# A change to a kernel

A Trainium2 kernel in Tile. Each change is traced through the code before it is run; then its result is given, and at the end why.

## The inputs

From the reference program:

~~~python
D_MODEL = 2048
BATCH = 1
SEQ = 256
DEPTH = 1
DEC_BATCH = 8
DEC_SEQ = 8
PAST_LEN = 2048
PAGE_SIZE = 128
D_MIX = D_MODEL
D_A = D_MIX // 2
A_HEADS = 8
A_EXPAND = 128
A_VDIM = D_A // A_HEADS
FORGET_DIM = A_HEADS * A_EXPAND
C_CONV = D_MIX - D_A
CONV_W = 31
CHUNK = 64
D_FF = 5632
MEM_LEN = 256
XA_HEADS = 4
XA_HDIM = 128
XA_DIM = XA_HEADS * XA_HDIM
D_IN = 2 * FORGET_DIM + 2 * D_A + 2 * C_CONV
EPS = 1e-6
FFN_RES = 0.5
kernel_name = 'hymba_hgrn2_conformer_macaron_step'
_drawn_inputs = setup_inputs
def setup_inputs(seed: int = 0) -> dict:
    key = jax.random.key(seed)
    ks = iter(jax.random.split(key, 48))
    def nrm(shape, scale):
        return scale * jax.random.normal(next(ks), shape, jnp.float32)
    def gain(shape):
        return 1.0 + nrm(shape, 0.05)
    return {
        'x_prompt': nrm((BATCH, SEQ, D_MODEL), 1.0),
        'x_sample': nrm((DEC_BATCH, DEC_SEQ, D_MODEL), 1.0),
        'mem_prompt': nrm((BATCH, MEM_LEN, D_MODEL), 1.0),
        'state_hgrn': nrm((DEPTH, DEC_BATCH, A_HEADS, A_EXPAND, A_VDIM), 0.1),
        'state_conv': nrm((DEPTH, DEC_BATCH, CONV_W - 1, C_CONV), 0.5),
        'cache_mem_k': nrm((DEPTH, DEC_BATCH, MEM_LEN, XA_HEADS, XA_HDIM), 1.0),
        'cache_mem_v': nrm((DEPTH, DEC_BATCH, MEM_LEN, XA_HEADS, XA_HDIM), 1.0),
        'norm_ffn1': gain((DEPTH, D_MODEL)),
        'ffn1_w_gate': nrm((DEPTH, D_MODEL, D_FF), D_MODEL ** -0.5),
        'ffn1_w_up': nrm((DEPTH, D_MODEL, D_FF), D_MODEL ** -0.5),
        'ffn1_w_down': nrm((DEPTH, D_FF, D_MODEL), D_FF ** -0.5),
        'norm_mix': gain((DEPTH, D_MODEL)),
        'w_in': nrm((DEPTH, D_MODEL, D_IN), D_MODEL ** -0.5),
        'hgrn_lb': nrm((DEPTH + 1, FORGET_DIM), 0.5),
        'hgrn_gnorm': gain((DEPTH, A_VDIM)),
        'conv_w': nrm((DEPTH, CONV_W, C_CONV), CONV_W ** -0.5),
        'conv_b': nrm((DEPTH, C_CONV), 0.02),
        'conv_ln_g': gain((DEPTH, C_CONV)),
        'conv_ln_b': nrm((DEPTH, C_CONV), 0.02),
        'w_out': nrm((DEPTH, D_MIX, D_MODEL), D_MIX ** -0.5),
        'norm_xattn': gain((DEPTH, D_MODEL)),
        'norm_mem': gain((DEPTH, D_MODEL)),
        'xattn_wq': nrm((DEPTH, D_MODEL, XA_DIM), D_MODEL ** -0.5),
        'xattn_wk': nrm((DEPTH, D_MODEL, XA_DIM), D_MODEL ** -0.5),
        'xattn_wv': nrm((DEPTH, D_MODEL, XA_DIM), D_MODEL ** -0.5),
        'xattn_wo': nrm((DEPTH, XA_DIM, D_MODEL), XA_DIM ** -0.5),
        'norm_ffn2': gain((DEPTH, D_MODEL)),
        'ffn2_w_gate': nrm((DEPTH, D_MODEL, D_FF), D_MODEL ** -0.5),
        'ffn2_w_up': nrm((DEPTH, D_MODEL, D_FF), D_MODEL ** -0.5),
        'ffn2_w_down': nrm((DEPTH, D_FF, D_MODEL), D_FF ** -0.5),
        'norm_final': gain((D_MODEL,)),
    }
def setup_inputs(seed=0):
    import zlib
    import numpy as np
    out = dict(_drawn_inputs(seed))
    spreads = {}
    factors = {'hgrn_gnorm': 3.158,
     'conv_b': 3.677,
     'conv_ln_b': 7.799,
     'norm_xattn': 8.0,
     'norm_ffn2': 3.359}
    for name, (base, spread) in spreads.items():
        noise = np.random.default_rng([zlib.crc32(name.encode()), seed]).standard_normal(out[name].shape)
        drawn = base * np.exp(spread * noise) if base else spread * noise
        out[name] = __import__('jax').numpy.asarray(drawn.astype(out[name].dtype))
    for name, factor in factors.items():
        out[name] = (out[name] * factor).astype(out[name].dtype)
    return out
~~~

## The kernel

This version passes the check below.

~~~python
import contextlib
import dataclasses
import numpy as np
import concourse.bacc as bacc
import concourse.bass as bass
import concourse.tile as tile
from concourse import bass_utils, mybir
F32 = mybir.dt.float32
F32R = mybir.dt.float32r
U8 = mybir.dt.uint8
AF = mybir.ActivationFunctionType
ALU = mybir.AluOpType
AX = mybir.AxisListType
P = 128
DM = 2048
KT = DM // P
FF = 5632
FT = FF // P
NP = 256
NS = 64
T = NP + NS
NSEQ = 8
TS = 8
NH = 8
NC = 8
TAPS = 31
PAD = TAPS - 1
USEQ = PAD + TS
UW = PAD + NP + NSEQ * USEQ
XH = 4
MEM = 256
XCUTS = ((0, 1), (1, 2), (2, 4), (4, 6), (6, 8), (8, 12), (12, 16))
HEAD = 5
EPS = 1e-6
PARTS = [8, 8, 8, 8, 8, 4]
LEVELS = [(0, T), (1, T), (2, T), (4, T), (8, NP), (16, NP), (32, NP)]
V_NORM = {"ffn1": 0, "mix": 16, "xattn": 32, "mem": 48, "ffn2": 64, "final": 80}
V_LB = 96
V_GN = 112
V_CB = 113
V_LG = 121
V_LBIAS = 129
V_CW = 137
V_TOT = V_CW + TAPS * NC
G_TOT = 2 * 3 * FT + 8 + 48 + 16 + 4 + 4
CRATE = 1.65
def mixer_order():
    convs = [("c", i) for i in range(NC)]
    heads = [("h", i) for i in range(NH)]
    return convs[:1] + [p for pair in zip(convs[1:], heads) for p in pair] + heads[-1:]
def restride(ap, offset, dims):
    base = ap.ap
    return dataclasses.replace(ap, offset=ap.offset + offset, ap=[list(base[0])] + [list(d) for d in dims])
def hymba(tc, A, O):
    nc = tc.nc
    count = [0]
    def tl(pool, shape, dt, tag, bufs):
        count[0] += 1
        return pool.tile(shape, dt, tag=tag, name=f"{tag}_{count[0]}", bufs=bufs)
    def after(ins, first):
        tc.add_manual_dep(
            ins.ins,
            first.ins.name,
            mybir.DependencyInfo(mybir.DependencyClass.NoSync, mybir.DependencyReason.DATA),
            reason="accumulation",
        )
    with (
        tc.tile_pool(name="const", bufs=1) as cp,
        tc.tile_pool(name="main", bufs=1) as mp,
        tc.tile_pool(name="psum", bufs=1, space=bass.MemoryType.PSUM) as pp,
    ):
        def phase(name):
            return tc.tile_pool(name=name, bufs=1, reuse_waits="tile")
        def acc():
            return tl(pp, [P, 512], F32, "acc", 4)
        def sm():
            return tl(pp, [P, 512], F32, "sm", 4)
        vec = cp.tile([P, V_TOT], F32, name="vec")
        x0 = cp.tile([P, KT + T], F32, name="x0")
        xparts = [x0[:, KT:].unsqueeze(1)]
        for k0, k1 in XCUTS[1:]:
            xparts.append(cp.tile([P, k1 - k0, T], F32, name=f"x{k0}"))
        xs = [xp[:, k - k0, :] for (k0, k1), xp in zip(XCUTS, xparts) for k in range(k0, k1)]
        ones = cp.tile([P, P], F32, name="ones")
        ident = cp.tile([P, P], F32, name="ident")
        eps = cp.tile([P, 1], F32, name="eps")
        msk = cp.tile([P, len(LEVELS), T], U8, name="msk")
        vmask = cp.tile([P, NSEQ], F32, name="vmask")
        sel = cp.tile([P, NS], F32, name="sel")
        at = [cp.tile([P, T], F32, name=f"at{i}") for i in range(2)]
        lb = cp.tile([P, NH], F32, name="lb")
        oml = cp.tile([P, NH], F32, name="oml")
        noml = cp.tile([P, NH], F32, name="noml")
        kT = cp.tile([P, XH, MEM], F32, name="kT")
        vM = cp.tile([P, 2, 512], F32, name="vM")
        rmem = cp.tile([P, MEM], F32, name="rmem")
        def norm(name, k):
            c = V_NORM[name] + k
            return vec[:, c : c + 1]
        def split(hi, lo, src):
            nc.scalar.copy(hi, src)
            nc.vector.tensor_tensor(lo, src, hi.bitcast(F32), ALU.subtract)
        def pair(tag, w=T):
            return (tl(mp, [P, w], F32R, tag + "h", 16), tl(mp, [P, w], F32R, tag + "l", 17 if tag == "h" else 16))
        fetched = [0]
        units = []
        upos = [0]
        ahead = [4]
        def load(cuts=(0, 1024)):
            raw = tl(mp, [P, 1024], F32, "raw", 3)
            g, u = divmod(fetched[0], 2)
            for a, b in zip(cuts, cuts[1:]):
                nc.sync.dma_start(raw[:, a:b], A["w"][g, :, u * 1024 + a : u * 1024 + b])
            fetched[0] += 1
            return raw
        def halves():
            units.append((tl(mp, [P, 1024], F32R, "whi", 4), tl(mp, [P, 1024], F32R, "wlo", 4)))
            return units[-1]
        early = []
        def fetch():
            with tc.high_priority():
                raw = early.pop(0) if early else load()
                split(*halves(), raw)
        def unit():
            while len(units) < 2 * G_TOT and len(units) < upos[0] + ahead[0]:
                fetch()
            u = units[upos[0]]
            units[upos[0]] = None
            upos[0] += 1
            return u
        queues = []
        def pump():
            for q in queues:
                q["due"] = q.get("due", 0) + q["rate"]
                while q["due"] >= 1:
                    q["due"] -= 1
                    while q["jobs"]:
                        try:
                            next(q["jobs"][0])
                            break
                        except StopIteration:
                            q["jobs"].pop(0)
        def drain():
            while any(q["jobs"] for q in queues):
                pump()
            queues.clear()
        mms = [0]
        pace = [4]
        def tick(n):
            mms[0] += n
            if mms[0] >= pace[0]:
                mms[0] -= pace[0]
                pump()
        def mm3(out, w, kk, xh, xl, first, last):
            hi = w[0][:, kk * P : (kk + 1) * P]
            lo = w[1][:, kk * P : (kk + 1) * P]
            nc.tensor.matmul(out, hi, xh, start=first, stop=False)
            nc.tensor.matmul(out, hi, xl, start=False, stop=False)
            nc.tensor.matmul(out, lo, xh, start=False, stop=last)
            tick(1)
        def strip(xg, ps, between=None):
            for half in range(2):
                if half and between is not None:
                    between()
                w = unit()
                for kk in range(8):
                    k = half * 8 + kk
                    mm3(ps, w, kk, *xg[k], k == 0, k == KT - 1)
        def root(r, ps, n):
            v = tl(mp, [P, r.shape[-1]], F32, "sq", 2)
            a = sm()[:, : r.shape[-1]]
            nc.scalar.activation(r, ps, AF.Sqrt, bias=eps, scale=1.0 / n)
            nc.scalar.activation(v, ps, AF.Identity, bias=eps, scale=1.0 / n)
            nc.vector.reciprocal(r, r)
            nc.scalar.activation(a, r, AF.Square)
            nc.vector.scalar_tensor_tensor(a, v, -0.5, a, ALU.mult, ALU.mult)
            nc.vector.scalar_tensor_tensor(r, a, 1.5, r, ALU.add, ALU.mult)
        class Stat:
            def __init__(self, tail=False):
                self.n = 0
                self.tail = tail
            def add(self, x):
                if self.n == 0:
                    self.total = tl(mp, [P, T], F32, "ssq", 1)
                    nc.scalar.activation(self.total, x, AF.Square)
                else:
                    s = tl(mp, [P, T], F32, "sq", 2)
                    nc.scalar.activation(s, x, AF.Square)
                    if self.n < KT - 1 or not self.tail:
                        nc.gpsimd.tensor_tensor(self.total, self.total, s, ALU.add)
                    else:
                        self.last = s
                self.n += 1
            def rstd(self):
                ps = sm()
                nc.tensor.matmul(ps[:, :T], ones, self.total, start=True, stop=not self.tail)
                if self.tail:
                    nc.tensor.matmul(ps[:, :T], ones, self.last, start=False, stop=True)
                r = tl(mp, [P, T], F32, "r", 1)
                root(r, ps[:, :T], DM)
                return r
        def scaled_split(k, name, gain=None):
            h, l = pair("xg")
            gain = norm(name, k) if gain is None else gain
            nc.scalar.activation(h, xs[k], AF.Copy, scale=gain)
            nc.vector.scalar_tensor_tensor(l, xs[k], gain, h.bitcast(F32), ALU.mult, ALU.subtract)
            return h, l
        def ffn(pool, xg, root_of, done, setup=None, head=None, close=None):
            def gate(pg, r):
                t = tl(pool, [P, T], F32, "fa", 2)
                nc.vector.tensor_tensor(t, pg[:, :T], r, ALU.mult)
                nc.scalar.activation(t, t, AF.Silu)
                nc.vector.tensor_tensor(t, t, r, ALU.mult)
                return t
            def up(pu, t):
                hp = pair("h")
                h = tl(pool, [P, T], F32, "fb", 2)
                nc.vector.tensor_tensor(h, pu[:, :T], t, ALU.mult)
                split(*hp, h)
                return hp
            for pi, np_ in enumerate(PARTS):
                last_part = pi == len(PARTS) - 1
                hs = []
                if pi == 0 and head is not None:
                    r, strips_ = head(xg)
                    for pg, pu in strips_:
                        t = gate(pg, r)
                        if pu is None:
                            pu = acc()
                            strip(xg, pu[:, :T])
                        hs.append(up(pu, t))
                while len(hs) < np_:
                    if last_part and close is not None:
                        close(len(hs))
                    pg = acc()
                    strip(xg, pg[:, :T])
                    if pi == 0 and not hs:
                        r = root_of()
                    t = gate(pg, r)
                    pu = acc()
                    strip(xg, pu[:, :T])
                    hs.append(up(pu, t))
                w = None
                if last_part and close is not None:
                    close(np_)
                for n in range(KT):
                    if n * np_ % 8 == 0:
                        w = unit()
                    ps = acc()
                    for kk in range(np_):
                        mm3(ps[:, :T], w, n * np_ % 8 + kk, *hs[kk], kk == 0, kk == np_ - 1)
                    nc.vector.scalar_tensor_tensor(xs[n], ps[:, :T], 0.5, xs[n], ALU.mult, ALU.add)
                    if last_part:
                        done(n)
                if pi == 0 and setup is not None:
                    setup(pool)
        def first_strips(xg):
            with tc.manual_schedule():
                nc.gpsimd.memset(ones, 1.0)
                nc.gpsimd.memset(eps, EPS)
                warm = sm()
                for _ in range(8):
                    nc.tensor.matmul(warm[:, :P], ones, ones, start=True, stop=True)
                table = cp.tile([P, 1], F32, name="table")
                nc.scalar.copy(table, eps)
                nc.sync.dma_start(x0, A["x"][:, : KT + T])
                def load_x(i, queue):
                    k0, k1 = XCUTS[i]
                    queue.dma_start(xparts[i].rearrange("p a b -> p (a b)"), A["x"][:, KT + k0 * T : KT + k1 * T])
                load_x(1, nc.scalar)
                nblocks = KT * HEAD
                raws = [load((0, 256, 1024)), load()]
                load_x(2, nc.sync)
                raws.append(load())
                parts = list(range(3, len(XCUTS)))
                sq = []
                def x_tile(k):
                    if k:
                        xg.append(scaled_split(k, "ffn1", x0[:, k : k + 1]))
                    else:
                        h, l = pair("xg")
                        gain = x0[:, :1]
                        nc.vector.tensor_scalar(h, xs[0], gain, None, ALU.mult)
                        nc.vector.scalar_tensor_tensor(l, xs[0], gain, h.bitcast(F32), ALU.mult, ALU.subtract)
                        xg.append((h, l))
                def square(k):
                    if k == 0:
                        sq.append(tl(mp, [P, T], F32, "ssq", 1))
                        nc.scalar.activation(sq[0], xs[0], AF.Square)
                    else:
                        q = tl(mp, [P, T], F32, "sq", 2)
                        nc.scalar.activation(q, xs[k], AF.Square)
                        nc.vector.tensor_tensor(sq[0], sq[0], q, ALU.add)
                def cast(u, a, b):
                    if a == 0:
                        halves()
                    hi, lo = units[u]
                    split(hi[:, a:b], lo[:, a:b], raws[u][:, a:b])
                    if b == 1024:
                        if fetched[0] < nblocks // 8 + 4:
                            raws.append(load())
                        if parts:
                            load_x(parts.pop(0), nc.sync)
                        if len(raws) == 8:
                            nc.sync.dma_start(vec, A["vec"])
                work = []
                for k in range(KT):
                    work.append((k * HEAD, 0, x_tile, (k,)))
                    if k > 2:
                        work.append((k * HEAD + 2, 2, square, (k - 3,)))
                work += [(nblocks - 8 + 2 * k, 2, square, (KT - 3 + k,)) for k in range(3)]
                for u in range(nblocks // 8 + 2):
                    step = 256 if u == 0 else 512 if u == 1 else 1024
                    for a in range(0, 1024, step):
                        work.append((u * 8 + a // P, 1, cast, (u, a, a + step)))
                work.sort(key=lambda z: z[:2])
                ps = [sm() for _ in range(2)] + [acc() for _ in range(HEAD - 2)]
                for i in range(nblocks):
                    while work and work[0][0] <= i + 8:
                        _, _, f, args = work.pop(0)
                        f(*args)
                    if i % 8 == 0:
                        w = units[upos[0]]
                        units[upos[0]] = None
                        upos[0] += 1
                    k = i // HEAD
                    mm3(ps[i % HEAD][:, :T], w, i % 8, *xg[k], k == 0, k == KT - 1)
                while work:
                    _, _, f, args = work.pop(0)
                    f(*args)
                early.extend(raws[len(units) :])
                tot = sm()
                nc.tensor.matmul(tot[:, :T], ones, sq[0], start=True, stop=True)
                r = tl(mp, [P, T], F32, "r", 1)
                root(r, tot[:, :T], DM)
            tc.no_sync_barrier()
            ps.append(None)
            return r, list(zip(ps[::2], ps[1::2]))
        mems = []
        def setup(fp):
            nc.sync.dma_start(ident, A["ident"])
            nc.sync.dma_start(vmask, A["vmask"])
            nc.sync.dma_start(sel, A["sel"])
            for i0 in range(0, len(LEVELS), 3):
                i1 = min(i0 + 3, len(LEVELS))
                t = tl(fp, [P, 3, T], F32, "t4k", 2)
                nc.sync.dma_start(t[:, : i1 - i0], A["msk"][:, i0:i1, :])
                nc.vector.tensor_copy(msk[:, i0:i1, :], t[:, : i1 - i0])
            nc.gpsimd.memset(at[0], 0.0)
            nc.gpsimd.memset(at[1], 0.0)
            l0 = vec[:, V_LB : V_LB + NH]
            l1 = vec[:, V_LB + NH : V_LB + 2 * NH]
            lmax = cp.tile([P, NH], F32, name="lmax")
            le0 = cp.tile([P, NH], F32, name="le0")
            le1 = cp.tile([P, NH], F32, name="le1")
            nc.vector.tensor_tensor(lmax, l0, l1, ALU.max)
            nc.vector.tensor_tensor(le0, l0, lmax, ALU.subtract)
            nc.vector.tensor_tensor(le1, l1, lmax, ALU.subtract)
            nc.scalar.activation(le0, le0, AF.Exp)
            nc.scalar.activation(le1, le1, AF.Exp)
            nc.vector.tensor_tensor(le1, le0, le1, ALU.add)
            nc.vector.reciprocal(le1, le1)
            nc.vector.tensor_tensor(lb, le0, le1, ALU.mult)
            nc.vector.tensor_scalar(oml, lb, -1.0, 1.0, ALU.mult, ALU.add)
            nc.vector.tensor_scalar(noml, lb, 1.0, None, ALU.subtract)
            mtot = tl(fp, [P, 1024], F32, "mtot", 1)
            for g in range(4):
                m = fp.tile([P, 4, MEM], F32, name=f"mem{g}")
                mems.append(m)
                flat = m.rearrange("p a b -> p (a b)")
                nc.sync.dma_start(flat, A["mem"][:, g, :])
                if g == 0:
                    nc.scalar.activation(mtot, flat, AF.Square)
                else:
                    s = tl(fp, [P, 1024], F32, "t4k", 2)
                    nc.scalar.activation(s, flat, AF.Square)
                    nc.gpsimd.tensor_tensor(mtot, mtot, s, ALU.add)
            nc.gpsimd.tensor_tensor(mtot[:, :512], mtot[:, :512], mtot[:, 512:], ALU.add)
            nc.gpsimd.tensor_tensor(mtot[:, :MEM], mtot[:, :MEM], mtot[:, MEM:512], ALU.add)
            ps = sm()
            nc.tensor.matmul(ps[:, :MEM], ones, mtot[:, :MEM], start=True, stop=True)
            root(rmem, ps[:, :MEM], DM)
        with phase("ffn1") as fp:
            stat1 = Stat(True)
            mpairs = []
            def mem_tiles(n):
                for k in range(len(mpairs), n):
                    mx = mems[k // 4][:, k % 4, :]
                    nc.vector.scalar_tensor_tensor(mx, mx, norm("mem", k), rmem, ALU.mult, ALU.mult)
                    mpairs.append(pair("h", MEM))
                    split(*mpairs[k], mx)
            order = contextlib.ExitStack()
            def close(n):
                if n == PARTS[-1]:
                    order.enter_context(tc.manual_schedule(engines={mybir.EngineType.PE}))
                else:
                    mem_tiles(3 * n)
            ffn(fp, [], None, lambda n: stat1.add(xs[n]), setup, first_strips, close)
            mem_tiles(KT)
            pv = [acc() for _ in range(4)]
            xg = []
            for k in range(KT):
                mh, ml = mpairs[k]
                w = unit()
                for mt in range(2):
                    a = slice(mt * P, (mt + 1) * P)
                    for i in range(2):
                        b = slice(i * 512, i * 512 + 512)
                        ps = pv[2 * i + mt]
                        nc.tensor.matmul(ps, mh[:, a], w[0][:, b], start=k == 0, stop=False)
                        nc.tensor.matmul(ps, mh[:, a], w[1][:, b], start=False, stop=False)
                        nc.tensor.matmul(ps, ml[:, a], w[0][:, b], start=False, stop=k == KT - 1)
                if k == 2:
                    r = stat1.rstd()
                    for n in range(KT):
                        t = tl(fp, [P, T], F32, "gt", 2)
                        nc.vector.scalar_tensor_tensor(t, xs[n], norm("mix", n), r, ALU.mult, ALU.mult)
                        hp = pair("xg")
                        split(*hp, t)
                        xg.append(hp)
            for mt in range(2):
                nc.scalar.copy(vM[:, mt, :], pv[mt])
            nc.sync.dma_start(O["mv"], vM)
            kM = tl(fp, [P, 2, 512], F32, "t4k", 2)
            for mt in range(2):
                nc.scalar.copy(kM[:, mt, :], pv[2 + mt])
            nc.sync.dma_start(O["mk"], kM)
            order.close()
        with phase("mixer") as wk:
            def tmp(tag, bufs=2, w=T):
                return tl(wk, [P, w], F32, tag, bufs)
            qpad = wk.tile([P, NSEQ, 32], F32, name="qpad")
            nc.gpsimd.memset(qpad, 0.0)
            dws = [None] * NC
            csum = []
            oc = [None] * KT
            def keys():
                for h in range(XH):
                    ps = sm()
                    for mt in range(2):
                        s = slice(mt * P, (mt + 1) * P)
                        nc.tensor.transpose(ps[:, s], kM[:, mt, h * P : (h + 1) * P], ident)
                    nc.scalar.copy(kT[:, h, :], ps[:, :MEM])
            def conv_in(c):
                u = tl(wk, [P, UW], F32, "u", 3)
                nc.gpsimd.memset(u[:, :PAD], 0.0)
                nc.sync.dma_start(u[:, PAD + NP :], A["conv"][c])
                pa, pb = acc(), acc()
                strip(xg, pa[:, :T])
                if c == 0:
                    keys()
                strip(xg, pb[:, :T])
                us = u[:, PAD + NP :].rearrange("p (s j) -> p s j", j=USEQ)
                sg = tmp("sg", 1)
                nc.scalar.activation(sg, pb[:, :T], AF.Sigmoid)
                nc.vector.tensor_tensor(u[:, PAD : PAD + NP], pa[:, :NP], sg[:, :NP], ALU.mult)
                nc.vector.tensor_tensor(
                    us[:, :, PAD:],
                    pa[:, NP:T].rearrange("p (s j) -> p s j", j=TS),
                    sg[:, NP:].rearrange("p (s j) -> p s j", j=TS),
                    ALU.mult,
                )
                nc.sync.dma_start(O["conv"][c], u[:, NP:])
                return u, us
            def conv_taps(c, u, us):
                dw = tl(mp, [P, T], F32, "hl", 17)
                ds = dw[:, NP:].rearrange("p (s j) -> p s j", j=TS)
                cb = vec[:, V_CB + c : V_CB + c + 1]
                c0 = V_CW + c * TAPS
                wide = restride(vec[:, c0 : c0 + TAPS], 0, [[0, 2], [0, TS], [1, TAPS]])
                for j in range(TAPS):
                    cw = vec[:, c0 + j : c0 + j + 1]
                    if j == 0:
                        nc.vector.tensor_scalar(dw[:, :NP], u[:, :NP], cw, cb, ALU.mult, ALU.add)
                    else:
                        nc.vector.scalar_tensor_tensor(dw[:, :NP], u[:, j : j + NP], cw, dw[:, :NP], ALU.mult, ALU.add)
                    if j % 8 == 7 or j == TAPS - 1:
                        g = j // 8
                        pr = tl(wk, [P, 2, TS, TAPS], F32, "taps", 1)
                        win = restride(us[:, 2 * g : 2 * g + 2, :], 0, [[USEQ, 2], [1, TS], [1, TAPS]])
                        nc.vector.tensor_tensor(pr, win, wide, ALU.mult)
                        yield
                        nc.vector.tensor_reduce(ds[:, 2 * g : 2 * g + 2, :], pr, AX.X, ALU.add)
                    yield
                nc.scalar.activation(dw[:, NP:], dw[:, NP:], AF.Identity, bias=cb)
                dws[c] = dw
                if c == 0:
                    csum.append(tmp("csum", 1))
                    nc.scalar.copy(csum[0], dw)
                else:
                    nc.vector.tensor_tensor(csum[0], csum[0], dw, ALU.add)
            def conv_norm():
                ps = sm()
                nc.tensor.matmul(ps[:, :T], ones, csum[0], start=True, stop=True)
                mu = tmp("mu", 1)
                nc.scalar.mul(mu, ps[:, :T], 1.0 / (NC * P))
                vs = tmp("csum", 1)
                yield
                for c in range(NC):
                    nc.vector.tensor_tensor(dws[c], dws[c], mu, ALU.subtract)
                    if c == 0:
                        nc.scalar.activation(vs, dws[c], AF.Square)
                    else:
                        s = tl(mp, [P, T], F32, "sq", 2)
                        nc.scalar.activation(s, dws[c], AF.Square)
                        nc.vector.tensor_tensor(vs, vs, s, ALU.add)
                    yield
                ps = sm()
                nc.tensor.matmul(ps[:, :T], ones, vs, start=True, stop=True)
                rs = tmp("mu", 1)
                root(rs, ps[:, :T], NC * P)
                yield
                for c in range(NC):
                    nc.vector.tensor_tensor(dws[c], dws[c], rs, ALU.mult)
                    nc.scalar.activation(
                        dws[c],
                        dws[c],
                        AF.Silu,
                        bias=vec[:, V_LBIAS + c : V_LBIAS + c + 1],
                        scale=vec[:, V_LG + c : V_LG + c + 1],
                    )
                    oc[NH + c] = pair("h")
                    split(*oc[NH + c], dws[c])
                    yield
            def head_in(h):
                s0 = tl(wk, [P, NSEQ, P], F32, "t4", 4)
                nc.sync.dma_start(s0, A["s0"][h])
                pf = acc()
                strip(xg, pf[:, :T])
                f = tmp("f")
                nc.scalar.activation(f, pf[:, :T], AF.Sigmoid)
                qk = tl(wk, [P, 2 * T], F32, "qk", 2)
                q, k = qk[:, :T], qk[:, T:]
                nc.scalar.activation(k, f, AF.Identity, bias=oml[:, h : h + 1], scale=noml[:, h : h + 1])
                nc.scalar.activation(f, f, AF.Identity, bias=lb[:, h : h + 1], scale=oml[:, h : h + 1])
                pq = acc()
                strip(xg, pq[:, :T])
                nc.scalar.activation(q, pq[:, :T], AF.Silu)
                late = {}
                hq["jobs"].append(head(h, s0, f, qk, late))
                pi = acc()
                strip(xg, pi[:, :T])
                vT = tmp("vT")
                nc.scalar.copy(vT, pi[:, :T])
                late["v"] = vT
                pg = acc()
                strip(xg, pg[:, :T])
                gt = tmp("gt")
                nc.scalar.activation(gt, pg[:, :T], AF.Silu)
                late["g"] = gt
            def to_tokens(src, tag, bufs):
                ps = sm()
                for b, t0 in enumerate((0, P, T - P)):
                    nc.tensor.transpose(ps[:, b * P : (b + 1) * P], src[:, t0 : t0 + P], ident)
                out = tl(wk, [P, 3, P], F32, tag, bufs)
                nc.scalar.copy(out.rearrange("p a b -> p (a b)"), ps[:, : 3 * P])
                return out
            def head(h, s0, f, qk, late):
                q, k = qk[:, :T], qk[:, T:]
                a = at[h % 2]
                fall = tmp("fall", 2)
                fp = f
                foff = 0
                yield
                yield
                for i, (H, w) in enumerate(LEVELS):
                    g = sm()
                    for b in range(2):
                        s = slice(b * P, (b + 1) * P)
                        nc.tensor.matmul(g[:, s], k[:, s], q[:, s], start=True, stop=True)
                    if w == T:
                        nc.tensor.matmul(g[:, NP:T], k[:, T - P :], q[:, NP:], start=True, stop=True)
                    if H == 0:
                        nc.vector.tensor_tensor(q, q, f, ALU.mult)
                    else:
                        nb = w // (2 * H)
                        dst = restride(qk, H, [[T - H, 2], [2 * H, nb], [1, H]])
                        mul = restride(fp, 0, [[1, 2], [2, nb], [0, H]])
                        nc.vector.tensor_tensor(dst, dst, mul, ALU.mult)
                        nf = fall[:, foff : foff + nb]
                        nc.vector.tensor_tensor(nf, restride(fp, 0, [[2, nb]]), restride(fp, 1, [[2, nb]]), ALU.mult)
                        if H == 4:
                            f8 = foff + NP // 8
                        fp = nf
                        foff += nb
                    if H == 0:
                        nc.vector.copy_predicated(a, msk[:, i, :], g[:, :T])
                    else:
                        nc.vector.copy_predicated(
                            *(restride(z, H, [[2 * H, nb], [1, H]]) for z in (a, msk[:, i, :], g))
                        )
                    yield
                    if h < NH - 1:
                        yield
                f64 = foff - NP // 64
                nc.scalar.copy(
                    restride(qpad.rearrange("p a b -> p (a b)"), 0, [[64, 4], [40, 2], [1, TS]]),
                    restride(q, NP, [[2 * TS, 4], [TS, 2], [1, TS]]),
                )
                ket = to_tokens(k, "ket", 2)
                yield
                vt = to_tokens(late["v"], "vt", 2)
                up = slice(64, P)
                vm = tl(wk, [P, NSEQ, P], F32, "t4", 4)
                for i in range(NSEQ):
                    nc.scalar.activation(vm[up, i, :], vt[up, 2, :], AF.Copy, scale=vmask[up, i : i + 1])
                yield
                px = sm()
                for i2 in range(2):
                    for c in range(4):
                        i = 2 * c + i2
                        rows = slice(32 * c, 32 * c + 32)
                        nc.tensor.matmul(
                            px[rows, :P],
                            qpad[:, i, :],
                            s0[:, i, :],
                            start=i2 == 0,
                            stop=i2 == 1,
                            tile_position=(0, 32 * c),
                        )
                xi = tl(wk, [P, P], F32, "xi", 1)
                nc.scalar.copy(xi, px[:, :P])
                yield
                po = sm()
                first = nc.tensor.matmul(po[:, :P], vt[:, 0, :], a[:, :P], start=True, stop=False, skip_group_check=True)
                def more(*args):
                    after(nc.tensor.matmul(*args, start=False, stop=True, skip_group_check=True), first)
                more(po[:, P:NP], vt[:, 1, :], a[:, P:NP])
                more(po[:, NP:T], vt[:, 2, :], a[:, NP:])
                more(po[:, NP:T], xi, sel)
                yield
                for i in range(NSEQ):
                    nc.scalar.activation(s0[:, i, :], s0[:, i, :], AF.Copy, scale=fall[:, f8 + i : f8 + i + 1])
                pu = [sm(), sm()]
                st = tl(wk, [P, 4, P], F32, "st", 1)
                for c in range(4):
                    rows = slice((c % 2) * 64, (c % 2) * 64 + 64)
                    cs = slice(c // 2 * P, (c // 2 + 1) * P)
                    nc.tensor.matmul(pu[c % 2][:, cs], ket[rows, c // 2, :], vt[rows, c // 2, :], start=True, stop=True)
                yield
                for c in range(4):
                    cs = slice(c // 2 * P, (c // 2 + 1) * P)
                    if c == 0:
                        nc.vector.tensor_copy(st[:, 0, :], pu[0][:, cs])
                    else:
                        nc.vector.scalar_tensor_tensor(
                            st[:, c, :], st[:, c - 1, :], fall[:, f64 + c : f64 + c + 1], pu[c % 2][:, cs], ALU.mult, ALU.add
                        )
                nc.sync.dma_start(O["sp"][h], st[:, 3, :])
                yield
                for c in range(3):
                    s = slice((c + 1) * 64, (c + 2) * 64)
                    more(po[:, s], st[:, c, :], q[:, s])
                yield
                o2 = tmp("vT")
                nc.scalar.activation(o2, po[:, :T], AF.Square)
                yield
                for b in range(2):
                    rows = slice(64 + 32 * b, 96 + 32 * b)
                    ps = sm()
                    nc.tensor.matmul(
                        ps,
                        ket[rows, 2, :],
                        vm[rows, 4 * b : 4 * b + 4, :].rearrange("p a b -> p (a b)"),
                        start=True,
                        stop=True,
                        tile_position=(64 + 32 * b, 0),
                    )
                    so = s0[:, 4 * b : 4 * b + 4, :].rearrange("p a b -> p (a b)")
                    nc.vector.tensor_tensor(so, so, ps, ALU.add)
                nc.sync.dma_start(O["ss"][h], s0)
                ps = sm()
                nc.tensor.matmul(ps[:, :T], ones, o2, start=True, stop=True)
                root(o2, ps[:, :T], P)
                yield
                nc.vector.tensor_tensor(o2, po[:, :T], o2, ALU.mult)
                nc.vector.scalar_tensor_tensor(o2, o2, vec[:, V_GN : V_GN + 1], late["g"], ALU.mult, ALU.mult)
                oc[h] = pair("h")
                split(*oc[h], o2)
            hq = {"rate": 1, "jobs": []}
            cq = {"rate": CRATE, "jobs": []}
            queues.extend([hq, cq])
            for kind, i in mixer_order():
                if kind == "c":
                    cq["jobs"].append(conv_taps(i, *conv_in(i)))
                    if i == NC - 1:
                        cq["jobs"].append(conv_norm())
                else:
                    head_in(i)
            while cq["jobs"]:
                pump()
            stat = Stat(True)
            xg = []
            for part in range(2):
                if part:
                    drain()
                for n in range(KT):
                    ps = acc()
                    w = unit()
                    for kk in range(8):
                        mm3(ps[:, :T], w, kk, *oc[(1 - part) * NH + kk], kk == 0, kk == 7)
                    nc.vector.tensor_tensor(xs[n], ps[:, :T], xs[n], ALU.add)
                    if part:
                        xg.append(scaled_split(n, "xattn"))
                        stat.add(xs[n])
        with phase("xattn") as ap:
            scale = float(128.0**-0.5)
            roots = []
            qs = []
            qms = []
            os_ = []
            pm = ap.tile([P, 1024], F32, name="pm")
            nc.gpsimd.memset(pm, 0.0)
            for h in range(XH):
                qm = ap.tile([P, NSEQ, 32], F32, name=f"qm{h}")
                nc.gpsimd.memset(qm, 0.0)
                qms.append(qm)
            kv = {}
            def load_kv(name, j):
                for g in range(4):
                    t = tl(ap, [P, 1024], F32, "kv", 8)
                    nc.sync.dma_start(t, A[name][j, g])
                    kv[name, j, g] = t
            def exps(ps, out, n, sums):
                mx = tl(ap, [P, n], F32, f"mx{n}", 2)
                nc.vector.tensor_reduce(mx, ps, AX.X, ALU.max)
                nc.vector.tensor_scalar(mx, mx, -scale, None, ALU.mult)
                for j in range(n):
                    nc.scalar.activation(
                        out[:, j, :], ps[:, j, :], AF.Exp, bias=mx[:, j : j + 1], scale=scale, accum_out=sums[:, j : j + 1]
                    )
                nc.vector.reciprocal(sums, sums)
            def qstrip(h):
                ps = acc()
                strip(xg, ps[:, :T], (lambda: roots.append(stat.rstd())) if h == 0 else None)
                q = tl(ap, [P, T], F32, "q", XH)
                nc.vector.tensor_tensor(q, ps[:, :T], roots[0], ALU.mult)
                nc.gpsimd.tensor_copy(
                    restride(qms[h].rearrange("p a b -> p (a b)"), 0, [[128, 2], [40, 4], [1, TS]]),
                    restride(q, NP, [[32, 2], [TS, 4], [1, TS]]),
                )
                qs.append(q)
                os_.append(pair("h"))
            def attend(h):
                for _ in range(5 if h == 0 else 2):
                    yield
                ps = sm()
                for j in range(2):
                    nc.tensor.matmul(
                        ps[:, j * 256 : (j + 1) * 256], qs[h][:, j * P : (j + 1) * P], kT[:, h, :], start=True, stop=True
                    )
                pr = tl(ap, [P, 2, MEM], F32, "pr", 2)
                sums = tl(ap, [P, 2], F32, "sums", 2)
                exps(ps.rearrange("p (a b) -> p a b", a=2), pr, 2, sums)
                for j in range(2):
                    nc.vector.tensor_scalar(pr[:, j, :], pr[:, j, :], sums[:, j : j + 1], None, ALU.mult)
                yield
                yield
                pt = sm()
                for mc in range(2):
                    for j in range(2):
                        nc.tensor.transpose(
                            pt[:, mc * 256 + j * P : mc * 256 + (j + 1) * P], pr[:, j, mc * P : (mc + 1) * P], ident
                        )
                pT = tl(ap, [P, 2, NP], F32, "pT", 2)
                nc.scalar.copy(pT.rearrange("p a b -> p (a b)"), pt)
                yield
                po = sm()
                for mc in range(2):
                    nc.tensor.matmul(
                        po[:, :NP], vM[:, mc, h * P : (h + 1) * P], pT[:, mc, :], start=mc == 0, stop=mc == 1
                    )
                split(os_[h][0][:, :NP], os_[h][1][:, :NP], po[:, :NP])
            def attend_sample(j):
                yield
                yield
                ps = sm()
                for i4 in range(4):
                    for c in range(4):
                        h, i = 2 * j + c // 2, (c % 2) * 4 + i4
                        nc.tensor.matmul(
                            ps[c * 32 : (c + 1) * 32, :MEM],
                            qms[h][:, i, :],
                            kv["ck", j, i // 2][:, ((i % 2) * 2 + c // 2) * MEM : ((i % 2) * 2 + c // 2 + 1) * MEM],
                            start=i4 == 0,
                            stop=i4 == 3,
                            tile_position=(0, c * 32),
                        )
                pr = tl(ap, [P, 1, MEM], F32, "prs", 2)
                sums = tl(ap, [P, 1], F32, "sums1", 2)
                exps(ps[:, :MEM].unsqueeze(1), pr, 1, sums)
                yield
                yield
                pt = sm()
                for mc in range(2):
                    nc.tensor.transpose(pt[:, mc * P : (mc + 1) * P], pr[:, 0, mc * P : (mc + 1) * P], ident)
                nc.vector.tensor_copy(
                    restride(pm, 0, [[P, 8], [40, 4], [1, TS]]), pt[:, :256].rearrange("p (a b c) -> p a b c", a=8, b=4)
                )
                yield
                po = sm()
                for mc in range(2):
                    for i4 in range(4):
                        for c in range(4):
                            i = (c % 2) * 4 + i4
                            b = mc * 512 + c * 128 + i4 * 32
                            v0 = (i % 2) * 512 + mc * 256 + (c // 2) * P
                            nc.tensor.matmul(
                                po[c * 32 : (c + 1) * 32, :P],
                                pm[:, b : b + 32],
                                kv["cv", j, i // 2][:, v0 : v0 + P],
                                start=mc == 0 and i4 == 0,
                                stop=mc == 1 and i4 == 3,
                                tile_position=(0, c * 32),
                            )
                on = tl(ap, [P, P], F32, "on", 1)
                nc.vector.tensor_scalar(on, po[:, :P], sums, None, ALU.mult)
                yield
                pt = sm()
                nc.tensor.transpose(pt[:, :P], on, ident)
                for c in range(2):
                    h = 2 * j + c
                    split(os_[h][0][:, NP:], os_[h][1][:, NP:], pt[:, c * 64 : (c + 1) * 64])
            aq = {"rate": 1, "jobs": []}
            sq = {"rate": 1, "jobs": []}
            queues.extend([aq, sq])
            pace[0] = 2
            load_kv("ck", 0)
            load_kv("cv", 0)
            load_kv("ck", 1)
            load_kv("cv", 1)
            for h in range(XH):
                qstrip(h)
                aq["jobs"].append(attend(h))
                if h % 2:
                    sq["jobs"].append(attend_sample(h // 2))
            drain()
            stat = Stat()
            xg = []
            for n in range(KT):
                if n % 2 == 0:
                    w = unit()
                ps = acc()
                for kk in range(XH):
                    mm3(ps[:, :T], w, n % 2 * 4 + kk, *os_[kk], kk == 0, kk == XH - 1)
                nc.vector.tensor_tensor(xs[n], ps[:, :T], xs[n], ALU.add)
                xg.append(scaled_split(n, "ffn2"))
                stat.add(xs[n])
        with phase("ffn2") as fp:
            prev, stat1 = stat, Stat(True)
            def last(n):
                stat1.add(xs[n])
                nc.scalar.activation(xs[n], xs[n], AF.Copy, scale=norm("final", n))
                if n == 1:
                    warm = cp.tile([P, 1], F32, name="warm")
                    nc.scalar.activation(warm, stat1.total[:, :1], AF.Sqrt)
            ffn(fp, xg, prev.rstd, last)
            r = stat1.rstd()
            for (k0, k1), y in zip(XCUTS, xparts):
                nc.vector.tensor_tensor(y, y, r.unsqueeze(1).to_broadcast([P, k1 - k0, T]), ALU.mult)
                nc.sync.dma_start(O["y"][:, k0:k1, :], y)
def strips(w):
    k, n = w.shape
    a = w.reshape(k // P, P, n // P, P).transpose(2, 1, 0, 3)
    return a.reshape(n // P, P, k)
def downs(w):
    out = []
    f0 = 0
    for np_ in PARTS:
        a = w[f0 * P : (f0 + np_) * P].reshape(np_, P, KT, P).transpose(2, 1, 0, 3)
        g = 16 // np_
        a = a.reshape(KT // g, g, P, np_ * P).transpose(0, 2, 1, 3)
        out.append(a.reshape(KT // g, P, 2048))
        f0 += np_
    return out
def ffn_groups(w_gate, w_up, w_down, head=0):
    g, u, d = strips(w_gate), strips(w_up), downs(w_down)
    out = []
    both = [w[j] for j in range(FT) for w in (g, u)]
    if head:
        a = np.stack(both[:head], axis=1)
        a = a.reshape(P, head, KT, P).transpose(0, 2, 1, 3).reshape(P, -1, 2048)
        out.append(a.transpose(1, 0, 2))
    f0 = 0
    for pi, np_ in enumerate(PARTS):
        out += [w[None] for w in both[max(2 * f0, head) : 2 * (f0 + np_)]]
        out.append(d[pi])
        f0 += np_
    return out
def pack(i):
    f = {k: np.asarray(v) for k, v in i.items()}
    groups = ffn_groups(f["ffn1_w_gate"][0], f["ffn1_w_up"][0], f["ffn1_w_down"][0], HEAD)
    kv = np.concatenate([f["xattn_wv"][0], f["xattn_wk"][0]], axis=1)
    groups.append(kv.reshape(8, 2, P, 1024).transpose(0, 2, 1, 3).reshape(8, P, 2048))
    win = strips(f["w_in"][0])
    for kind, j in mixer_order():
        cols = (32 + j, 40 + j) if kind == "c" else (8 + j, j, 16 + j, 24 + j)
        groups += [win[c : c + 1] for c in cols]
    wout = strips(f["w_out"][0])
    for half in (wout[:, :, 1024:], wout[:, :, :1024]):
        groups.append(half.reshape(8, 2, P, 1024).transpose(0, 2, 1, 3).reshape(8, P, 2048))
    groups.append(strips(f["xattn_wq"][0]))
    wo = strips(f["xattn_wo"][0])
    groups.append(wo.reshape(4, 4, P, 512).transpose(0, 2, 1, 3).reshape(4, P, 2048))
    groups += ffn_groups(f["ffn2_w_gate"][0], f["ffn2_w_up"][0], f["ffn2_w_down"][0])
    w = np.concatenate(groups, axis=0)
    x = np.concatenate([f["x_prompt"][0], f["x_sample"].reshape(NS, DM)], axis=0)
    x = x.T.reshape(KT, P, T).transpose(1, 0, 2).reshape(P, KT * T)
    x = np.concatenate([f["norm_ffn1"].reshape(KT, P).T, x], axis=1)
    mem = np.ascontiguousarray(f["mem_prompt"][0].T.reshape(KT, P, MEM).transpose(1, 0, 2)).reshape(P, 4, 1024)
    def cols(v):
        return v.reshape(-1, P).T
    vec = np.concatenate(
        [cols(f[n]) for n in ("norm_ffn1", "norm_mix", "norm_xattn", "norm_mem", "norm_ffn2", "norm_final")]
        + [cols(f[n]) for n in ("hgrn_lb", "hgrn_gnorm", "conv_b", "conv_ln_g", "conv_ln_b")]
        + [f["conv_w"][0].reshape(TAPS, NC, P).transpose(2, 1, 0).reshape(P, NC * TAPS)],
        axis=1,
    )
    s0 = np.ascontiguousarray(f["state_hgrn"][0].transpose(1, 2, 0, 3))
    buf = np.zeros((NC, P, NSEQ, USEQ), np.float32)
    buf[:, :, :, :PAD] = f["state_conv"][0].reshape(NSEQ, PAD, NC, P).transpose(2, 3, 0, 1)
    ck = f["cache_mem_k"][0].reshape(4, 2, MEM, 2, 2, P).transpose(3, 0, 5, 1, 4, 2)
    cv = f["cache_mem_v"][0].reshape(4, 2, 2, P, 2, 2, P).transpose(4, 0, 3, 1, 2, 5, 6)
    msk = np.zeros((P, len(LEVELS), T), np.float32)
    rows = np.arange(P)[:, None]
    for t0 in (0, P, NP):
        n = min(P, T - t0)
        base = t0 if t0 < NP else T - P
        s = base + rows
        t = t0 + np.arange(n)[None, :]
        for j, (H, wd) in enumerate(LEVELS):
            if t0 >= wd:
                continue
            if H == 0:
                m = s == t
            else:
                m = (s // (2 * H) == t // (2 * H)) & (s % (2 * H) < H) & (t % (2 * H) >= H)
            msk[:, j, t0 : t0 + n] = m
    vmask = np.zeros((P, NSEQ), np.float32)
    for j in range(NSEQ):
        vmask[64 + j * TS : 64 + (j + 1) * TS, j] = 1.0
    sel = np.zeros((P, NS), np.float32)
    for j in range(NS):
        sel[j // 16 * 32 + j % 16, j] = 1.0
    return {
        "w": w,
        "x": x,
        "mem": mem,
        "vec": np.ascontiguousarray(vec),
        "s0": s0,
        "conv": buf.reshape(NC, P, NSEQ * USEQ),
        "ck": np.ascontiguousarray(ck).reshape(2, 4, P, 1024),
        "cv": np.ascontiguousarray(cv).reshape(2, 4, P, 1024),
        "ident": np.eye(P, dtype=np.float32),
        "msk": msk,
        "vmask": vmask,
        "sel": sel,
    }
OUTS = {
    "y": (P, KT, T),
    "sp": (NH, P, P),
    "ss": (NH, P, NSEQ, P),
    "conv": (NC, P, PAD + NSEQ * USEQ),
    "mk": (P, 2, XH * P),
    "mv": (P, 2, XH * P),
}
def kernel(**inputs):
    arrays = {"in_" + k: v for k, v in pack(inputs).items()}
    nc = bacc.Bacc("TRN2", target_bir_lowering=False, num_devices=1, dynamic_dma_scratch_size=1024)
    A = {
        k[3:]: nc.dram_tensor(k, v.shape, mybir.dt.from_np(v.dtype), kind="ExternalInput").ap()
        for k, v in arrays.items()
    }
    O = {k: nc.dram_tensor("out_" + k, s, F32, kind="ExternalOutput").ap() for k, s in OUTS.items()}
    with tile.TileContext(nc) as tc:
        hymba(tc, A, O)
    res = bass_utils.run_bass_kernel_spmd(nc, [arrays], core_ids=[0]).results[0]
    got = {k: np.asarray(res["out_" + k]) for k in OUTS}
    y = got["y"].transpose(2, 1, 0).reshape(T, DM)
    conv = got["conv"]
    cs = conv[:, :, PAD:].reshape(NC, P, NSEQ, USEQ)[:, :, :, TS:]
    return (
        np.ascontiguousarray(y[:NP]).reshape(1, NP, DM),
        np.ascontiguousarray(y[NP:]).reshape(NSEQ, TS, DM),
        got["sp"].reshape(1, 1, NH, P, P),
        np.ascontiguousarray(conv[:, :, :PAD].transpose(2, 0, 1)).reshape(1, 1, PAD, NC * P),
        np.ascontiguousarray(got["mk"].transpose(1, 0, 2)).reshape(1, 1, MEM, XH, P),
        np.ascontiguousarray(got["mv"].transpose(1, 0, 2)).reshape(1, 1, MEM, XH, P),
        np.ascontiguousarray(got["ss"].transpose(2, 0, 1, 3)).reshape(1, NSEQ, NH, P, P),
        np.ascontiguousarray(cs.transpose(2, 3, 0, 1)).reshape(1, NSEQ, PAD, NC * P),
    )
~~~

## The check

Each version is built for the chip and then run in the instruction-level simulator with its race detector on. The run must end, and the outputs must be finite and agree with the reference within bounds. A version can fail by a data race, a semaphore race, a deadlock, NaN or inf, wrong values, a read of memory that it has not written, or a refusal by the build. The simulator fills memory that was never written with NaN and refuses most reads of bytes that still belong to an earlier tile. Tile gives a tile its slot at its first write; tiles of one tag take their slots in the order in which the code first writes them, while other ready work may be reordered; a deadlock over slots is found when the kernel is built.

## Change 1, to the kernel above

~~~diff
--- before.py
+++ after.py
@@ -850,14 +850,53 @@
             prev, stat1 = stat, Stat(True)
             def last(n):
                 stat1.add(xs[n])
-                nc.scalar.activation(xs[n], xs[n], AF.Copy, scale=norm("final", n))
+                if n < KT - 1:
+                    nc.scalar.activation(xs[n], xs[n], AF.Copy, scale=norm("final", n))
                 if n == 1:
                     warm = cp.tile([P, 1], F32, name="warm")
                     nc.scalar.activation(warm, stat1.total[:, :1], AF.Sqrt)
             ffn(fp, xg, prev.rstd, last)
-            r = stat1.rstd()
-            for (k0, k1), y in zip(XCUTS, xparts):
-                nc.vector.tensor_tensor(y, y, r.unsqueeze(1).to_broadcast([P, k1 - k0, T]), ALU.mult)
+            blocks = (0, P, T - P)
+            ps = sm()
+            first = None
+            for src in (stat1.total, stat1.last):
+                for b, t0 in enumerate(blocks):
+                    ins = nc.tensor.matmul(
+                        ps[:, b : b + 1],
+                        src[:, t0 : t0 + P],
+                        ones[:, :1],
+                        start=first is None,
+                        stop=True,
+                        skip_group_check=True,
+                    )
+                    if first is None:
+                        first = ins
+                    else:
+                        after(ins, first)
+            small = [tl(fp, [P, 3], F32, "small", 3) for i in range(3)]
+            s, v, q = small
+            nc.scalar.activation(s, ps[:, :3], AF.Sqrt, bias=eps, scale=1.0 / DM)
+            nc.vector.tensor_scalar(v, ps[:, :3], 1.0 / DM, EPS, ALU.mult, ALU.add)
+            nc.scalar.activation(xs[KT - 1], xs[KT - 1], AF.Copy, scale=norm("final", KT - 1))
+            nc.vector.reciprocal(s, s)
+            nc.vector.tensor_tensor(q, s, s, ALU.mult)
+            nc.vector.scalar_tensor_tensor(q, v, -0.5, q, ALU.mult, ALU.mult)
+            nc.vector.scalar_tensor_tensor(s, q, 1.5, s, ALU.add, ALU.mult)
+            warm = sm()
+            for _ in range(5):
+                nc.tensor.matmul(warm[:, :P], stat1.last[:, :P], ident, start=True, stop=True)
+            pr = sm()
+            for b, cols in enumerate((slice(0, P), slice(0, P), slice(P - NS, P))):
+                nc.tensor.matmul(
+                    pr[:, blocks[b] + cols.start : blocks[b] + P], s[:, b : b + 1].to_broadcast([P, P]), ident[:, cols], start=True, stop=True
+                )
+            r = tl(mp, [P, T], F32, "r", 1)
+            nc.scalar.copy(r, pr[:, :T])
+            order = (0, *range(3, len(XCUTS))[::-1], 2, 1)
+            for i in order:
+                (k0, k1), y = XCUTS[i], xparts[i]
+                by = r if i else pr[:, :T]
+                nc.vector.tensor_tensor(y, y, by.unsqueeze(1).to_broadcast([P, k1 - k0, T]), ALU.mult)
                 nc.sync.dma_start(O["y"][:, k0:k1, :], y)
 def strips(w):
     k, n = w.shape
~~~

### Trace

1. The diff, in order.
   - `last(n)`: the in-place gain scaling of `xs[n]` now runs only for n < 15.
   - `stat1.rstd()` and its `root` go. Six matmuls into columns 0..2 of one `sm` bank replace the ones-matrix sum.
   - Three `small` [128, 3] tiles in `fp` hold a Newton step, and the delayed scaling of `xs[15]` sits inside it.
   - Five `warm` matmuls fill a second `sm` tile.
   - Three matmuls spread the result into `pr`, a third `sm` tile. `r` (tag `r`, 1 slot) is copied from it.
   - The output loop runs in a new order, and part 0 multiplies straight from PSUM.

2. Token sums. `blocks` is (0, 128, 192). For b=0 the stationary operand is `src[:, 0:128]` and the moving operand is `ones[:, :1]`, so `ps[p, 0]` is the sum over features of token p. b=1 covers tokens 128..255. b=2 reads `src[:, 192:320]`, which ends exactly at T=320, and gives token 192+p. Tokens 192..255 appear twice, in separate columns, so nothing is counted twice. `stat1.total` holds tiles 0..14. With `tail` true, the add at n=15 sets `self.last` instead. Both sources together cover all 16 tiles.

3. Do the accumulation flags work when three columns share one bank? Only the first matmul has `start=True`. The Trainium skill's PSUM page states that this clears the bits of the whole bank over the written quadrants, and that a matmul without it overwrites where the bit is clear and adds where it is set. Trip 1 sets column 0. Trips 2 and 3 find columns 1 and 2 clear and overwrite. Trips 4 to 6 add `stat1.last` to columns 0, 1 and 2. If the scheduler swapped the two sources for column 1, the sum would be the same. The one harmful order, some matmul ahead of the clearing one, is excluded by `after(ins, first)` on all five others. All 128 partitions are written by every one, so no quadrant carries stale data.

4. Are `stat1.total` and `stat1.last` still alive at these reads? `total` is the sole `ssq` slot and nothing writes `ssq` afterwards. `last` sits in one of two `sq` slots. Its later readers are three sums and the five warm matmuls, and no new `sq` tile follows because `root` is no longer called. Both stay valid.

5. Newton step. `s` = sqrt(sum/2048 + eps), `v` = sum/2048 + EPS, and `s` becomes 1/s. Then `q` = s², `q` = (-0.5·v)·q, and `s` = (q + 1.5)·s. That is s(1.5 - 0.5·v·s²), the same formula as `root`. All nine columns of `small` are written before they are read. `q` takes `s` twice from the same partitions, so no quadrant mismatch arises. Three 12-byte tiles are negligible beside the earlier phases' allocations.

6. ScalarE's Sqrt and VectorE's `tensor_scalar` both read `ps[:, :3]`, with no data edge between them. Could they collide in one bank? Read against read does raise an error on the chip. Tile, however, serializes any same-bank pair from two engines within one tensor, and both accesses name the same tile. The same applies to `nc.scalar.copy(r, pr[:, :T])` beside VectorE's part-0 multiply from `pr[:, :T]`. Two reads of one PSUM tile are therefore kept apart in both places.

7. Delayed scaling. In `last(15)`, Square reads unscaled `xs[15]` into `stat1.last`. The later Copy writes `xs[15]` in place, on the same engine and with the tile's write-after-read tracked. The consumer is part 6 (k 12..15), whose `tensor_tensor` is traced after the Copy. Tiles 0..14 are scaled once in `last`, and tile 15 once here. No gain is applied twice or lost.

8. Warm matmuls: `stat1.last[:, :128]` against `ident`, finite and loaded in `setup`, into their own bank, which nobody reads. Each has `start=True, stop=True`. Live `sm` tiles are `ps`, `warm` and `pr`, three of four slots. The earlier holders (`prev.rstd`'s sum and `root`'s `a`) have finished readers. No slot cycle appears.

9. Spread. `s[:, b:b+1].to_broadcast([P, P])` is stationary [128, 128] with S[k, m] = s[k, b]. Against `ident[:, cols]`, output (m, n) is s[cols.start + n, b].
   - b=0 fills `pr[:, 0:128]`.
   - b=1 fills `pr[:, 128:256]`.
   - b=2 has cols 64..127, writes `pr[:, 256:320]`, and holds s[64..127, 2], that is tokens 192+64 = 256 to 319.

   All 320 columns are written once, with the right token.

10. Each spread matmul has `start=True`. Does the third one destroy the first two? Only bits are cleared, not data, and no group adds later; `attend` packs its two halves into one bank in this way.

11. Is a zero-step stationary operand legal? Dim 0 still steps one row, and the later dim is a [0, 128] element step; an operand consists of start, step and count pairs. The Trainium skill's only limit on a stationary column step concerns fast weight load, from -1023 to 1024 and not for fp32. It names no ban on zero. Moving width 1 at a 4-byte offset meets element alignment. This remains the least certain operand for the builder.

12. `r` is a new tile in the single `r` slot. The old one, from `prev.rstd`, was last read by the final `gate`, before the down matmuls whose results feed this sum. Its release cannot depend on the new `r`.

13. Output loop. `range(3, 7)[::-1]` is 6, 5, 4, 3, so `order` is 0, 6, 5, 4, 3, 2, 1: all seven parts once. Part 0 has shape [128, 1, 320] and takes one PSUM input only, which VectorE allows. The others broadcast `r`. Each DMA reads a `y` tracked by Tile.

14. Names. `order` formerly held the ExitStack. `close` used it only in the first FFN, and `order.close()` has already run. `last` assigns its own local `warm`, and `first`, `s`, `q` and `v` are parameters or locals wherever nested functions use them. No closure is hijacked.

15. Weighing. The sums, flags, token mapping, gain order and slots all hold. The riskiest new access is the pair of cross-engine reads of `pr`, closed by Tile's bank serialization within the one `pr` tile. A smaller doubt is acceptance of the zero-step stationary `s`. The forecast is that the version passes.

Verdict before the run: it passes the check (chance of passing: 88 in 100).

### Result

The version passed the check. It also gave the right result on a Trainium2 chip.

## Why change 1 passed

A near version produced NaN or inf:

~~~text
output 0 (1, 256, 2048): relative error nan (under 2e-2 is asked for); farthest at (0, 0, 1536): nan for -0.5483438968658447; 131072 of 524288 elements are not finite
output 1 (8, 8, 2048): relative error nan (under 2e-2 is asked for); farthest at (0, 0, 1536): nan for 1.474281907081604; 32768 of 131072 elements are not finite
output 2 (1, 1, 8, 128, 128): relative error 1.634e-06 (under 2e-2 is asked for); farthest at (0, 0, 7, 81, 80): 1.5223718881607056 for 1.5223636627197266
output 3 (1, 1, 30, 1024): relative error 1.020e-06 (under 2e-2 is asked for); farthest at (0, 0, 8, 464): -2.024317979812622 for -2.024322748184204
[cut]
~~~

From that version to this one:

~~~diff
--- before.py
+++ after.py
@@ -893,5 +893,6 @@
             r = tl(mp, [P, T], F32, "r", 1)
             nc.scalar.copy(r, pr[:, :T])
-            for i in (0, 3, 4, 5, 2, 1):
+            order = (0, *range(3, len(XCUTS))[::-1], 2, 1)
+            for i in order:
                 (k0, k1), y = XCUTS[i], xparts[i]
                 by = r if i else pr[:, :T]
~~~

The easiest place to break is the hand-written list of output parts. `XCUTS` has seven entries, so `xparts` has indices 0 to 6, and `O["y"]` is written only by the DMA inside this loop. `order = (0, *range(3, len(XCUTS))[::-1], 2, 1)` gives 0, 6, 5, 4, 3, 2, 1: each part once, with part 0 taking `pr` and the others `r`.

The near version looped over `(0, 3, 4, 5, 2, 1)` and left out index 6, which is `(12, 16)`: k 12 to 15, features 1536 to 2047. Its message fits exactly. The farthest element is at feature 1536, and the non-finite counts are 256 × 512 = 131072 and 64 × 512 = 32768. That slice of `O["y"]` was never stored, and never-written memory is NaN by the check's terms. The printed outputs 2 and 3 are unaffected, having their own DMAs. The deciding rule comes from the code; the message confirms it.

The arithmetic holds beside it: only the first sum matmul carries `start`, and `after(ins, first)` orders the other five behind it.

The trace in hindsight. The forecast was right. Step 13 decided it by running `order` out to all seven parts; step 15, however, ranked the shared reads of `pr` as riskier. Two slips, both in step 11. First: "Moving width 1 at a 4-byte offset". The width-1 moving operand is `ones[:, :1]`, which starts at element 0; what lies at 4b bytes is the output column `ps[:, b : b + 1]` and the stationary `s[:, b : b + 1]`. Both are still fp32-aligned, so the conclusion stands. Second, the fast-weight-load range is not the "only limit" on a stationary column step: the Trainium skill's SBUF page also bounds an operand's later steps by a 16-bit field, though that does not bar a step of zero. The pass on the build, in the simulator and on the chip settles the doubt left in step 11 about the zero-step stationary operand, and no collision over `pr` showed.

To carry over. When a loop over output parts is reordered by a hand-written index list, expand the list and match it against every part, because each omitted index leaves a slice of the output that no DMA writes.
